# A change to a kernel

A Trainium2 kernel in Tile. Each change is traced through the code before it is run; then its result is given, and at the end why.

## The inputs

From the reference program:

~~~python
D_MODEL = 1024
BATCH = 1
SEQ = 1024
DEPTH = 1
MEM_LEN = 256
EPS = 1e-6
SSD_HEADS = 16
SSD_HEAD_DIM = 64
SSD_INNER = SSD_HEADS * SSD_HEAD_DIM
SSD_GROUPS = 2
SSD_STATE = 128
SSD_CONV = 4
SSD_CHUNK = 128
SSD_CONV_DIM = SSD_INNER + 2 * SSD_GROUPS * SSD_STATE
DT_MIN = 0.001
DT_MAX = 0.1
GMLP_GROUPS = 8
GMLP_INNER = 1024
GMLP_GROUP_DIM = GMLP_INNER // GMLP_GROUPS
GMLP_CHUNK = 128
XA_HEADS = 4
XA_HEAD_DIM = 256
XA_INNER = XA_HEADS * XA_HEAD_DIM
N_BRANCH = 3
BRANCH_WIDTH = 1024
IN_DIM = SSD_INNER + SSD_CONV_DIM + SSD_HEADS + 2 * GMLP_INNER + XA_INNER + N_BRANCH * D_MODEL
PEER_HEADS = 8
PEER_N_KEYS = 128
PEER_N_EXPERTS = PEER_N_KEYS * PEER_N_KEYS
PEER_QUERY_DIM = 256
PEER_HALF = PEER_QUERY_DIM // 2
PEER_TOPK = 16
PEER_TOKEN_BLOCK = 128
kernel_name = 'hybrid_ssd_gmlp_memxattn_peer'
_first_inputs = setup_inputs
_narrow_inputs = setup_inputs
~~~

The reference program's inputs, by name, type and shape:

~~~text
x: float32 [1, 1024, 1024]
mem: float32 [1, 256, 1024]
ln_mix: float32 [1, 1024]
w_in: float32 [1, 1024, 8720]
conv_w: float32 [1, 4, 1536]
conv_b: float32 [1, 1536]
dt_bias: float32 [1, 16]
a_log: float32 [1, 16]
d_skip: float32 [1, 16]
ssd_norm: float32 [1, 1024]
gmlp_norm: float32 [1, 1024]
w_spatial: float32 [1, 8, 128, 128]
b_spatial: float32 [1, 8, 128]
ln_mem: float32 [1, 1024]
w_mem_kv: float32 [1, 1024, 2048]
w_branch: float32 [1, 3, 1024, 1024]
w_out: float32 [1, 1024, 1024]
ln_ffn: float32 [1, 1024]
w_peer_q: float32 [1, 1024, 2048]
peer_keys: float32 [1, 8, 2, 128, 128]
peer_u: float32 [1, 16384, 1024]
peer_v: float32 [1, 16384, 1024]
ln_final: float32 [1024]
~~~

## The kernel

This version passes the check below. Parts that the changes do not touch are left out, as marked.

~~~python
from bisect import bisect_right
from contextlib import ExitStack, nullcontext
import concourse.bass as bass
import concourse.tile as tile
from concourse import mybir
from concourse._compat import with_exitstack
F32 = mybir.dt.float32
F32R = mybir.dt.float32r
BF16 = mybir.dt.bfloat16
I32 = mybir.dt.int32
U32 = mybir.dt.uint32
AF = mybir.ActivationFunctionType
ALU = mybir.AluOpType
AX = mybir.AxisListType
P = 128
D = 1024
KD = D // P
SEQ = 1024
T = 512
TT = T // P
BLOCKS = ((0, 256), (256, 512), (768, 256))
DENSE = 1
ROW0 = (0, 128, 768, 896)
EPS = 1e-6
NEG = -3.0e38
H_SSD = 16
HD = 64
NXBC = 12
MEM = 256
H_XA = 4
HEADS = 8
TOPK = 16
SLOTS = HEADS * TOPK
NI = 128
GRP = 6
GCH = 4
NDP = 22
STG = 32
AHEAD = 8
NG = 7
POOL_G = 3
LAG = 2
RATE_ROUTING, RATE_MIXER = (1.0, 0.3), (1.5, 0.5)
RATE_LAST = 0.5
ACT_SPILL = 56
FILL_ROUTING = (2, 3)
NQ_GATHER = 4
QUADS_GAP = 8
GATE_SPILL = 2
LO_MIXER, LO_DENSE = 0.34, 0.3
FA_XBC, FA_U, FA_Q, FA_G = 0, 12, 20, 28
FB_Z, FB_V = 0, 2
PK_LN_MIX, PK_GMLP, PK_LN_MEM, PK_CONVB, PK_CONVW, PK_SSD, PK_FFN = 0, 8, 16, 24, 36, 84, 92
RW_DTB, RW_ALOG, RW_DSK = 0, 16, 32
@with_exitstack
def layer_kernel(ctx, tc, a, out_d):
    nc = tc.nc
    const = ctx.enter_context(tc.tile_pool(name="const", bufs=1))
    gat = ctx.enter_context(tc.tile_pool(name="gat", bufs=1))
    wts = ctx.enter_context(tc.tile_pool(name="wts", bufs=3))
    actp = ctx.enter_context(tc.tile_pool(name="actp", bufs=4))
    sml = ctx.enter_context(tc.tile_pool(name="sml", bufs=2))
    psum = ctx.enter_context(tc.tile_pool(name="psum", bufs=4, space=bass.MemoryType.PSUM))
    drm = ctx.enter_context(tc.tile_pool(name="drm", bufs=1, space=bass.MemoryType.DRAM))
    mix = ExitStack()
    big = mix.enter_context(tc.tile_pool(name="big", bufs=2))
    tmp = mix.enter_context(tc.tile_pool(name="tmp", bufs=4))
    x_d = a["x"]
    def mm_ps():
        return psum.tile([P, 512], F32, tag="mm", name="mm_ps")
    def tp_ps():
        return psum.tile([P, 512], F32, tag="tp", name="tp_ps", bufs=2)
    def a16(dt=F32):
        return actp.tile([P, 4096], dt, tag="t16", name="a16")
    def b16(dt=F32):
        return big.tile([P, 4096], dt, tag="t16", name="b16")
    def t2(dt=F32):
        return tmp.tile([P, 512], dt, tag="t2", name="t2")
    def d2(dp, dt=F32):
        return dp.tile([P, T], dt, tag="d2", name="d2", bufs=NDP)
    def junk():
        return tmp.tile([P, D], BF16, tag="t2", name="junk")
    def col(v, n):
        return v[:, n:n + 1]
    ident = const.tile([P, P], F32, name="ident")
# ... lines 86 to 88 left out
    identb = const.tile([P, P], BF16, name="identb")
    nc.vector.tensor_copy(identb, ident)
    ones = const.tile([P, P], F32, name="ones")
    nc.vector.memset(ones, 1.0)
    triu = const.tile([P, P], F32, name="triu")
    nc.gpsimd.affine_select(out=triu, in_=ones, pattern=[[1, P]], compare_op=ALU.is_ge,
                            fill=0.0, base=0, channel_multiplier=-1)
    maskb = const.tile([P, P], BF16, name="maskb")
    iota = const.tile([P, P], F32, name="iota")
# ... lines 98 to 103 left out
    iota4 = const.tile([P, 16, 4], BF16, name="iota4")
    nc.gpsimd.iota(iota4, pattern=[[1, 16], [0, 4]], base=0, channel_multiplier=0,
                   allow_small_or_imprecise_dtypes=True)
    pk = const.tile([P, 100], F32, name="pk")
    nc.sync.dma_start(pk, a["packed"])
    rows = const.tile([P, 48], F32, name="rows")
    nc.sync.dma_start(rows, a["rows"].to_broadcast([P, 48]))
    a_neg = const.tile([P, 16], F32, name="a_neg")
    nc.scalar.activation(a_neg, rows[:, RW_ALOG:RW_ALOG + 16], AF.Exp)
    nc.vector.tensor_scalar(a_neg, a_neg, -1.0, None, op0=ALU.mult)
    carry = const.tile([P, NXBC, 3], F32, name="carry")
    prev = const.tile([P, D], F32, name="prev")
    x2_d = drm.tile([SEQ, D], F32, name="x2_d")
    xn_d = drm.tile([T, D], F32, name="xn_d")
    kv_d = drm.tile([P, 4096], F32, name="kv_d")
    NSP = ACT_SPILL
    act_d = drm.tile([NSP, P, T], F32, name="act_d")
    gate_d = [drm.tile([3 * KD, P, n], F32, name=f"gate_d{t}") for t, n in BLOCKS]
    g_d = drm.tile([T // STG, P, NI * STG], F32, name="g_d")
    def rstd_of(ss, n, tg=""):
        v = sml.tile([P, n], F32, tag="rs_v" + tg, name="rs_v")
        nc.vector.tensor_scalar(v, ss, 1.0 / D, EPS, op0=ALU.mult, op1=ALU.add)
        s = sml.tile([P, n], F32, tag="rs_s" + tg, name="rs_s")
        nc.scalar.activation(s, v, AF.Sqrt)
        r = sml.tile([P, n], F32, tag="rs_r" + tg, name="rs_r")
        nc.vector.reciprocal(r, s)
        nc.vector.tensor_tensor(r, r, v, op=ALU.mult)
        nc.vector.tensor_tensor(s, s, r, op=ALU.add)
        nc.vector.tensor_scalar(s, s, 0.5, None, op0=ALU.mult)
        nc.vector.reciprocal(r, s)
        return r
    def sumsq(dst, src, junk):
        nc.scalar.activation(junk, src, AF.Square, accum_out=dst)
    def split(hi, lo, src, eng=None):
        return (nc.scalar.copy(hi, src),
                (eng or nc.vector).tensor_tensor(lo, src, hi.bitcast(F32), op=ALU.subtract))
    marks, rate = [], [0.0]
    lo_dve, share = [0], [0.0]
    in_mix = [True]
    def unit(src, n=D, k=KD):
        prio = tc.cur_priority
        if in_mix[0] and len(marks) % 4 == 3:
            raw = tmp.tile([P, D], F32, tag="raw4", name="raw", bufs=1)
        else:
            raw = wts.tile([P, D], F32, tag="raw", name="raw")
        dst = raw[:, :n]
        if len(src.shape) == 3:
            dst = dst.rearrange("p (k c) -> p k c", k=src.shape[1])
        nc.sync.dma_start(dst, src)
        hi = wts.tile([P, D], F32R, tag="whi", name="whi")
        lo = wts.tile([P, D], F32R, tag="wlo", name="wlo")
        share[0] += lo_dve[0]
        on_dve = share[0] >= 1
        share[0] -= on_dve
        if on_dve or n < D:
            first, second = split(hi[:, :n], lo[:, :n], raw[:, :n], nc.vector if on_dve else nc.gpsimd)
        else:
            first = nc.scalar.copy(hi, raw)
            for h in (slice(0, n // 2), slice(n // 2, n)):
                second = nc.gpsimd.tensor_tensor(lo[:, h], raw[:, h], hi[:, h].bitcast(F32), op=ALU.subtract)
        marks.append((prio, first, marks[-1][2] if on_dve and marks else second, rate[0]))
        return (hi[:, :n].rearrange("p (k c) -> p k c", k=k), lo[:, :n].rearrange("p (k c) -> p k c", k=k))
    def mm3(ps, l_hi, l_lo, r_hi, r_lo, start, stop):
        nc.tensor.matmul(ps, lhsT=l_hi, rhs=r_hi, start=start, stop=False)
        nc.tensor.matmul(ps, lhsT=l_hi, rhs=r_lo, start=False, stop=False)
        nc.tensor.matmul(ps, lhsT=l_lo, rhs=r_hi, start=False, stop=stop)
    def feat(src, act, ps=None):
        hi, lo = unit(src)
        if ps is None:
            ps = mm_ps()[:, :act[0].shape[-1]]
        for k in range(KD):
            mm3(ps, hi[:, k, :], lo[:, k, :], act[0][:, k, :], act[1][:, k, :], k == 0, k == KD - 1)
        return ps
    def tok(src, act):
        nt = act[0].shape[-1] // P
        pss = [mm_ps() for _ in range(nt)]
        for kk in range(4):
            hi, lo = unit(src[kk], k=2)
            for t in range(nt):
                for j in range(2):
                    k = kk * 2 + j
                    s = slice(t * P, (t + 1) * P)
                    mm3(pss[t], act[0][:, k, s], act[1][:, k, s], hi[:, j, :], lo[:, j, :],
                        k == 0, k == KD - 1)
        return pss
    def act_tiles(n=T, of=a16):
        if n <= T // 2:
            t = of(F32R)
            return tuple(t[:, j * KD * n:(j + 1) * KD * n].rearrange("p (k t) -> p k t", k=KD) for j in range(2))
        return (a16(F32R).rearrange("p (k t) -> p k t", k=KD), a16(F32R).rearrange("p (k t) -> p k t", k=KD))
    def transposed(dst, src, t):
        ts = slice(t * P, (t + 1) * P)
        for k4 in range(2):
            ps = tp_ps()
            for j in range(4):
                k = k4 * 4 + j
                nc.tensor.transpose(ps[:, j * P:(j + 1) * P], src[:, k * P:(k + 1) * P], ident)
            split(dst[0][:, k4 * 4:k4 * 4 + 4, ts], dst[1][:, k4 * 4:k4 * 4 + 4, ts],
                  ps.rearrange("p (j t) -> p j t", j=4))
    def mem_norm():
        m_tok = b16().rearrange("p (t d) -> p t d", t=4)
        nc.sync.dma_start(m_tok[:, 0:2, :], a["mem"].rearrange("(t p) d -> p t d", p=P))
        ss = sml.tile([P, 2], F32, tag="ssm", name="ss")
        for t in range(2):
            sumsq(col(ss, t), m_tok[:, t, :], m_tok[:, 2 + t, :])
        r = rstd_of(ss, 2)
        for t in range(2):
            nc.vector.tensor_scalar(m_tok[:, t, :], m_tok[:, t, :], col(r, t), None, op0=ALU.mult)
        mT = a16(F32R)
        hi = mT[:, 0:2048].rearrange("p (k m) -> p k m", k=KD)
        lo = mT[:, 2048:4096].rearrange("p (k m) -> p k m", k=KD)
        for k in range(KD):
            ps = tp_ps()
            for t in range(2):
                nc.tensor.transpose(ps[:, t * P:(t + 1) * P], m_tok[:, t, k * P:(k + 1) * P], ident)
            g = col(pk, PK_LN_MEM + k)
            nc.scalar.activation(hi[:, k, :], ps[:, 0:256], AF.Copy, scale=g)
            nc.vector.scalar_tensor_tensor(lo[:, k, :], ps[:, 0:256], g, hi[:, k, :].bitcast(F32),
                                           op0=ALU.mult, op1=ALU.subtract)
        return hi, lo
    def mem_kv(mT):
        for f in range(8):
            ps = feat(a["kv_a"][f], mT)
# ... lines 227 to 236 left out
    def x_norm(b):
        t0, T = BLOCKS[b]
        TT = T // P
        x_sb = b16()[:, :TT * D].rearrange("p (t d) -> p t d", t=TT)
        ss = sml.tile([P, TT], F32, tag="ssx", name="ss")
        for t in range(TT):
            nc.sync.dma_start(x_sb[:, t, :], x_d[t0 + t * P:t0 + (t + 1) * P, :])
            sumsq(col(ss, t), x_sb[:, t, :], junk())
        r = rstd_of(ss, TT)
        for t in range(TT):
            nc.vector.tensor_scalar(x_sb[:, t, :], x_sb[:, t, :], col(r, t), None, op0=ALU.mult)
        return x_sb
    def x_turn(x_sb, gains):
        TT = x_sb.shape[1]
        hT = act_tiles(TT * P)
        for k in range(KD):
            ps = tp_ps()
            for t in range(TT):
                nc.tensor.transpose(ps[:, t * P:(t + 1) * P], x_sb[:, t, k * P:(k + 1) * P], ident)
            g = col(pk, gains + k)
            nc.scalar.activation(hT[0][:, k, :], ps[:, :TT * P], AF.Copy, scale=g)
            nc.vector.scalar_tensor_tensor(hT[1][:, k, :], ps[:, :TT * P], g, hT[0][:, k, :].bitcast(F32),
                                           op0=ALU.mult, op1=ALU.subtract)
        return hT
    def conv_tile(b, f, hT, dst, turned):
        T = hT[0].shape[-1]
        ps = feat(a["win_a"][FA_XBC + f], hT)
        cw = PK_CONVW + f * 4
        ac = t2()[:, :T]
        nc.scalar.activation(ac, ps, AF.Identity, bias=col(pk, PK_CONVB + f), scale=col(pk, cw + 3))
        if b > 0:
            nc.vector.scalar_tensor_tensor(ac[:, 0:3], ps[:, 0:3], col(pk, cw + 3), carry[:, f, :],
                                           op0=ALU.mult, op1=ALU.add)
        for j in range(3):
            s = 3 - j
            nc.vector.scalar_tensor_tensor(ac[:, s:T], ps[:, 0:T - s], col(pk, cw + j), ac[:, s:T],
                                           op0=ALU.mult, op1=ALU.add)
        if b + 1 < len(BLOCKS):
            nc.vector.tensor_scalar(carry[:, f, :], ps[:, T - 3:T], col(pk, cw), col(pk, PK_CONVB + f),
                                    op0=ALU.mult, op1=ALU.add)
            for j in (1, 2):
                nc.vector.scalar_tensor_tensor(carry[:, f, 0:3 - j], ps[:, T - 3 + j:T], col(pk, cw + j),
                                               carry[:, f, 0:3 - j], op0=ALU.mult, op1=ALU.add)
        src = ac if dst is None else dst
        nc.scalar.activation(src, ac, AF.Silu)
        if turned is not None:
            tp = tp_ps()
            for c in range(T // P):
                nc.tensor.transpose(tp[:, c * P:(c + 1) * P], src[:, c * P:(c + 1) * P], ident)
            nc.scalar.copy(turned, tp[:, :T].rearrange("p (c d) -> p c d", c=T // P))
    def sigmoid_gate(sg, hT, n, f):
        nc.scalar.activation(sg, feat(a["win_a"][FA_G + n * 8 + f], hT), AF.Sigmoid)
    def mixer(b, hT, lmt=None):
        t0, T = BLOCKS[b]
        TT = T // P
        NS = 16 * TT
        def tT():
            return t2()[:, :T]
        compact = b == len(BLOCKS) - 1
        main = b16()
        xy = main[:, :TT * D].rearrange("p (c d) -> p c d", c=TT)
        for f in range(4):
            conv_tile(b, f, hT, None, xy[:, :, f * P:(f + 1) * P])
            yield "conv"
        bc = main[:, 2048:] if compact else a16()
        tok0 = 4 * T if compact else 2048
        bcT = bc[:, 0:4 * T].rearrange("p (f t) -> p f t", f=4)
        btok = bc[:, tok0:tok0 + TT * 256].rearrange("p (c n) -> p c n", c=TT)
        nsm = [0]
        def s64():
            o = (tok0 + TT * 256 if compact else 3072) + NS * nsm[0]
            nsm[0] += 1
            return bc[:, o:o + NS].rearrange("p (c h) -> p c h", c=TT)
        hi, lo = unit(a["w_dt"], n=128)
        fps = mm_ps()[:, :T]
        for k in range(KD):
            mm3(fps[0:16, :], hi[:, k, :], lo[:, k, :], hT[0][:, k, :], hT[1][:, k, :], k == 0, k == KD - 1)
        dtT = tT()
        nc.scalar.copy(dtT[0:16, :], fps[0:16, :])
        conv_tile(b, 4, hT, None, xy[:, :, 4 * P:5 * P])
        yield "conv"
        dps = tp_ps()
        for t in range(TT):
            nc.tensor.transpose(dps[:, t * 16:(t + 1) * 16], dtT[0:16, t * P:(t + 1) * P], ident[0:16, 0:16])
        dr = s64()
        nc.vector.tensor_tensor(dr, dps[:, 0:NS].rearrange("p (c h) -> p c h", c=TT),
                                rows[:, None, RW_DTB:RW_DTB + 16].to_broadcast([P, TT, 16]), op=ALU.add)
        e = s64()
        nc.scalar.activation(e, dr, AF.Abs)
        nc.scalar.activation(e, e, AF.Exp, scale=-1.0)
        q = s64()
        nc.vector.tensor_scalar(q, e, 2.0, None, op0=ALU.add)
        nc.vector.reciprocal(q, q)
        nc.vector.tensor_tensor(q, q, e, op=ALU.mult)
        q2 = s64()
# ... lines 332 to 362 left out
        for f in (5, 6, 7):
            conv_tile(b, f, hT, None, xy[:, :, f * P:(f + 1) * P])
            yield "conv"
        def gate(n, f):
            sg = tT()
            if b > 0:
                nc.sync.dma_start(sg, gate_d[b][n * KD + f])
            else:
                sigmoid_gate(sg, hT, n, f)
            return sg
# ... lines 373 to 439 left out
        for j in range(2):
            yield "gap"
            pss = tok(a["win_b"][FB_Z + j], hT)
            for t in range(TT):
                zt = t2()
                nc.scalar.activation(zt, pss[t], AF.Silu)
                ys = xy[:, t, j * 512:(j + 1) * 512]
                nc.vector.tensor_tensor(ys, ys, zt, op=ALU.mult)
        ss = sml.tile([P, TT], F32, tag="ss", name="ss")
        for t in range(TT):
            sumsq(col(ss, t), xy[:, t, :], junk())
        r = rstd_of(ss, TT)
        for t in range(TT):
            nc.vector.tensor_scalar(xy[:, t, :], xy[:, t, :], col(r, t), None, op0=ALU.mult)
        vg = (main[:, 2048:] if compact else b16()[:, :TT * D]).rearrange("p (t d) -> p t d", t=TT)
        ss2 = sml.tile([P, 2, TT], F32, tag="ss2", name="ss2")
        for j in range(2):
            pss = tok(a["win_b"][FB_V + j], hT)
            for t in range(TT):
                vs = vg[:, t, j * 512:(j + 1) * 512]
                nc.scalar.activation(vs, pss[t], AF.Gelu_apprx_tanh)
                sumsq(ss2[:, j, t:t + 1], vs, junk()[:, 0:512])
        yield "gap"
        yT = x_turn(xy, PK_SSD)
        merged = (main if compact else b16())[:, :KD * T].rearrange("p (k t) -> p k t", k=KD)
        def branch(n, yT):
            for f in range(KD):
                if f % 2:
                    yield "gap"
                sg = gate(n, f)
                pp = feat(a["br_a"][n * 8 + f], yT)
                if n == 0:
                    nc.vector.tensor_tensor(merged[:, f, :], sg, pp, op=ALU.mult)
                else:
                    nc.vector.tensor_tensor(sg, sg, pp, op=ALU.mult)
                    nc.gpsimd.tensor_tensor(merged[:, f, :], merged[:, f, :], sg, op=ALU.add)
        yield from branch(0, yT)
        ss = sml.tile([P, TT], F32, tag="ss", name="ss")
# ... lines 478 to 482 left out
        yT = act_tiles(T)
        def gated(g):
            up = feat(a["win_a"][FA_U + g], hT)
            ug = tT()
            nc.scalar.activation(ug, up, AF.Gelu_apprx_tanh)
            return ug
        def spatial(g):
            wsp = sml.tile([P, P], F32, tag="w128", name="wsp", bufs=4)
            nc.sync.dma_start(wsp, a["w_spT"][g])
            nc.gpsimd.affine_select(out=wsp, in_=wsp, pattern=[[1, P]], compare_op=ALU.is_ge,
                                    fill=0.0, base=0, channel_multiplier=-1)
            return wsp
        ug_next, wsp_next = gated(0), spatial(0)
        for g in range(8):
# ... lines 497 to 502 left out
            for c in range(TT):
                nc.tensor.matmul(mp[:, c * P:(c + 1) * P], lhsT=vg[:, c, g * P:(g + 1) * P], rhs=wsp,
                                 start=True, stop=True)
            bs = sml.tile([P, P], F32, tag="w128", name="bs", bufs=4)
            nc.sync.dma_start(bs, a["b_spatial"][g:g + 1, :].to_broadcast([P, P]))
            m1 = tT()
            nc.vector.scalar_tensor_tensor(m1.rearrange("p (c t) -> p c t", c=TT), mp.rearrange("p (c t) -> p c t", c=TT),
                                           col(pk, PK_GMLP + g), bs[:, None, :].to_broadcast([P, TT, P]),
                                           op0=ALU.mult, op1=ALU.add)
            nc.gpsimd.tensor_tensor(m1, m1, ug, op=ALU.mult)
            split(yT[0][:, g, :], yT[1][:, g, :], m1)
        yield from branch(1, yT)
        kv = b16()
        nc.sync.dma_start(kv, kv_d)
        kT = kv[:, 0:2048].rearrange("p (f m) -> p f m", f=8)
        vm = kv[:, 2048:4096].rearrange("p (t d) -> p t d", t=2)
        yT = act_tiles(T)
        def query(h):
            qs = []
            for j in range(2):
                qp = feat(a["win_a"][FA_Q + 2 * h + j], hT)
                qt = tT()
                nc.scalar.activation(qt, qp, AF.Copy, scale=1.0 / 16.0)
                qs.append(qt)
            return qs
        def attend(h, qs):
            prs = []
            for t2_ in range(TT // 2):
                sp = mm_ps().rearrange("p (u m) -> p u m", u=2)
                for u in range(2):
                    t = t2_ * 2 + u
                    for j in range(2):
                        nc.tensor.matmul(sp[:, u, :], lhsT=qs[j][:, t * P:(t + 1) * P], rhs=kT[:, 2 * h + j, :],
                                         start=(j == 0), stop=(j == 1))
                mx = sml.tile([P, 2], F32, tag="mx", name="mx")
                nc.vector.tensor_reduce(mx, sp, axis=AX.X, op=ALU.max, negate=True)
                pr = t2().rearrange("p (u m) -> p u m", u=2)
                sm = sml.tile([P, 2], F32, tag="sm", name="sm")
                for u in range(2):
                    nc.scalar.activation(pr[:, u, :], sp[:, u, :], AF.Exp, bias=col(mx, u), accum_out=col(sm, u))
                nc.vector.reciprocal(sm, sm)
                nc.vector.tensor_tensor(pr, pr, sm[:, :, None].to_broadcast([P, 2, 256]), op=ALU.mult)
                prs.append(pr)
            return prs
        def turn_probs(prs):
            if compact:
                both = tp_ps()
                pT = [both[:, 0:T], both[:, T:2 * T]]
            else:
                pT = [tp_ps()[:, :T], tp_ps()[:, :T]]
            for t in range(TT):
                for j in range(2):
                    nc.tensor.transpose(pT[j][:, t * P:(t + 1) * P], prs[t // 2][:, t % 2, j * P:(j + 1) * P], ident)
            pTs = []
            for j in range(2):
                p_sb = tT()
                (nc.vector.tensor_copy if j else nc.scalar.copy)(p_sb, pT[j])
                pTs.append(p_sb)
            return pTs
        def values(h, pTs):
            for f in range(2):
                op = mm_ps()[:, :T]
                for j in range(2):
                    nc.tensor.matmul(op, lhsT=vm[:, j, h * 256 + f * P:h * 256 + (f + 1) * P], rhs=pTs[j],
                                     start=(j == 0), stop=(j == 1))
                split(yT[0][:, 2 * h + f, :], yT[1][:, 2 * h + f, :], op)
        prs = attend(0, query(0))
        for h in range(1, H_XA):
            yield "gap"
# ... lines 572 to 576 left out
        yield "gap"
        values(H_XA - 1, pTs)
        yield "attended"
        x2 = (main[:, 2048:] if compact else b16()[:, :TT * D]).rearrange("p (t d) -> p t d", t=TT)
        nc.sync.dma_start(x2, x_d[t0:t0 + T, :].rearrange("(t p) d -> p t d", p=P))
        yield from branch(2, yT)
        yield "gap"
        mT = act_tiles(T)
        for k in range(KD):
            split(mT[0][:, k, :], mT[1][:, k, :], merged[:, k, :])
        ss2 = sml.tile([P, 2, TT], F32, tag="ss2", name="ss2")
        for j in range(2):
            pss = tok(a["out_b"][j], mT)
            for t in range(TT):
                xs = x2[:, t, j * 512:(j + 1) * 512]
                nc.vector.tensor_tensor(xs, pss[t], xs, op=ALU.add)
                sumsq(ss2[:, j, t:t + 1], xs, junk()[:, 0:512])
        ss = sml.tile([P, TT], F32, tag="ss", name="ss")
        nc.vector.tensor_tensor(ss, ss2[:, 0, :], ss2[:, 1, :], op=ALU.add)
        r = rstd_of(ss, TT)
        for t in range(TT):
            nc.sync.dma_start(x2_d[t0 + t * P:t0 + (t + 1) * P, :], x2[:, t, :])
        yield "gap"
        if b == DENSE:
            for t in range(TT):
                nc.vector.tensor_scalar(x2[:, t, :], x2[:, t, :], col(r, t), None, op0=ALU.mult)
            yield "normed"
            yield x_turn(x2, PK_FFN)
            return
        for j in range(2):
            js = slice(j * 512, (j + 1) * 512)
            frow = t2()
            nc.sync.dma_start(frow, a["ln_ffn"][:, js].to_broadcast([P, 512]))
            for t in range(TT):
                nc.vector.scalar_tensor_tensor(x2[:, t, js], x2[:, t, js], col(r, t), frow, op0=ALU.mult, op1=ALU.mult)
        yield "normed"
        xnT = act_tiles(T)
        for t in range(TT):
            n = ROW0.index(t0) + t
            nc.sync.dma_start(xn_d[n * P:(n + 1) * P, :], x2[:, t, :])
            transposed(xnT, x2[:, t, :], t)
        yield xnT
    def routing(xnT, rt, gt, eid=None, ij=None, beside=lambda: None):
        T = xnT[0].shape[-1]
        TT = T // P
        NK = 16 * TT
        U = 16 * NK
# ... lines 624 to 627 left out
        cand = rt[:, 7 * U // 2:7 * U // 2 + 112 * TT].rearrange("p (t c) -> p t c", t=TT)
        qp = feat(a["pq_a"][0], xnT)
        for h in range(HEADS):
            topv = sml.tile([P, TT, 2, 16], F32, tag="topv", name="topv")
            topi = sml.tile([P, TT, 2, 16], F32, tag="topi", name="topi")
            for i in range(2):
                l = 2 * h + i
                qt = t2()[:, :T]
                nc.scalar.copy(qt, qp)
                if l + 1 < 2 * HEADS:
                    qp = feat(a["pq_a"][l + 1], xnT)
                ky = sml.tile([P, P], F32, tag="w128", name="ky", bufs=4)
# ... lines 640 to 646 left out
                ti = sml.tile([P, TT, 16], U32, tag="ti", name="ti")
                for t in range(TT):
# ... lines 649 to 652 left out
                    s2 = sml.tile([P, P], F32, tag="s2", name="s2")
# ... lines 654 to 664 left out
            bp = sml.tile([P, TT, 16], U32, tag="bp", name="bp")
            for t in range(TT):
# ... lines 667 to 670 left out
                c2 = sml.tile([P, 112], F32, tag="s2", name="c2")
# ... lines 672 to 675 left out
            pf = sml.tile([P, 5, NK], F32, tag="pf", name="pf", bufs=1)
            pi = sml.tile([P, 3, NK], U32, tag="pi", name="pi", bufs=1)
# ... lines 678 to 682 left out
            ab = sml.tile([P, 2, NK], BF16, tag="ab", name="ab")
# ... lines 684 to 709 left out
            mx = sml.tile([P, 2, TT], F32, tag="gm", name="gm")
# ... lines 711 to 717 left out
    def final_rows(tt, acc):
        rs = slice(ROW0[tt], ROW0[tt] + P)
        row = gat.tile([P, D], F32, tag="held", name="row", bufs=1)
        out = gat.tile([P, D], F32, tag=f"g4{NG - 1}", name="fin", bufs=1)
        ss = sml.tile([P, 1], F32, tag="ssg", name="ssf", bufs=1)
        sumsq(ss, acc, out)
        r = rstd_of(ss, 1, "g")
        nc.sync.dma_start(row, a["ln_final"].to_broadcast([P, D]))
        nc.vector.scalar_tensor_tensor(out, acc, r, row, op0=ALU.mult, op1=ALU.mult)
        nc.sync.dma_start(out_d[rs, :], out)
    def held(src):
        stage = gat.tile([P, D], F32, tag="held", name="stage", bufs=1)
        nc.sync.dma_start(stage, src)
        ps = psum.tile([P, D], F32, tag="row", name="row_ps", bufs=1)
        nc.scalar.copy(ps, stage)
        return ps
    def gathered(tt, eid, gt):
        def slot(k, half):
            return tt * SLOTS + (half * SLOTS + k) / 2
        def rows_of(table, k, half):
            n = slot(k, half)
            m0, m1 = pace(n), pace(n, LAG)
            if m0:
                tc.cur_priority = m0[0]
            g = gat.tile([P, D], F32, tag=f"g4{k % slots(n)}", name="g4", bufs=1)
            with (tc.issue_after(m0[2].ins) if m0 else nullcontext()):
                nc.gpsimd.indirect_dma_start(out=g, out_offset=None, in_=a[table],
                                             in_offset=bass.IndirectOffsetOnAxis(ap=eid[:, k:k + 1], axis=0))
            if m0:
                tc.cur_priority = m1[0]
            return g, m1
        yield slot(0, 0)
        xn = held(xn_d[tt * P:(tt + 1) * P, :])
        w = gat.tile([P, SLOTS], F32, tag="dots", name="dots", bufs=2)
        for k in range(SLOTS):
            yield slot(k, 0)
            g, m1 = rows_of("u", k, 0)
            nc.vector.scalar_tensor_tensor(g, g, 1.0, xn, op0=ALU.mult, op1=ALU.mult, accum_out=col(w, k))
        with (tc.issue_after(m1[1].ins) if m1 else nullcontext()):
            nc.scalar.activation(w, w, AF.Gelu_apprx_tanh)
        nc.vector.tensor_tensor(w, w, gt, op=ALU.mult)
        acc = held(x2_d[ROW0[tt]:ROW0[tt] + P, :])
        for k in range(SLOTS):
            yield slot(k, 1)
# ... lines 762 to 764 left out
    def gate_matrix(ij, gt):
        nq = [0]
        for t in range(TT):
            tp = tp_ps()
            wide = gat.tile([P, D], F32, tag=f"g4{NG - 1}", name="wide", bufs=1)[:, 0:2 * P].rearrange("p (n s) -> p n s", n=2)
            nc.vector.tensor_copy(wide, ij[:, :, t, :])
            for n, v in enumerate((wide[:, 1, :], gt[:, t, :], wide[:, 0, :])):
                nc.tensor.transpose(tp[:, n * P:(n + 1) * P], v, ident)
            tr = sml.tile([P, P], F32, tag="tr", name="tr", bufs=2)
            nc.scalar.copy(tr, tp[:, P:2 * P])
            for s in range(P // STG):
                stage = b16().rearrange("p (i t) -> p i t", t=STG)
                for q in range(STG // 4):
                    m0 = s * STG + q * 4
                    quad = gat.tile([P, D], F32, tag=f"g4{NQ_GATHER + nq[0] % (NG - NQ_GATHER)}", name="quad", bufs=1)
                    nq[0] += 1
                    quad = quad.rearrange("p (n t i) -> p n t i", n=2, t=4)
                    for n in (1, 0):
                        nc.vector.tensor_tensor(quad[:, n], iota[:, None, :].to_broadcast([P, 4, P]),
                                                tp[:, 2 * n * P + m0:2 * n * P + m0 + 4, None].to_broadcast([P, 4, P]),
                                                op=ALU.is_equal)
                    oj, oi = quad[:, 0], quad[:, 1]
                    nc.gpsimd.tensor_tensor(oi[:, 0:POOL_G], oi[:, 0:POOL_G],
                                            tr[:, m0:m0 + POOL_G, None].to_broadcast([P, POOL_G, P]), op=ALU.mult)
                    for u in range(POOL_G, 4):
                        nc.scalar.activation(oi[:, u], oi[:, u], AF.Copy, scale=tr[:, m0 + u:m0 + u + 1])
                    ps = mm_ps()
                    for u in range(4):
                        nc.tensor.matmul(ps[:, u * P:(u + 1) * P], lhsT=oj[:, u, :], rhs=oi[:, u, :],
                                         start=True, stop=True)
                    nc.scalar.copy(stage[:, :, q * 4:q * 4 + 4].rearrange("p i t -> p t i"),
                                   ps.rearrange("p (t i) -> p t i", t=4))
                    if q == STG // 4 - 1:
                        nc.sync.dma_start(g_d[t * (P // STG) + s], stage.rearrange("p i t -> p (i t)"))
                    yield
    def dense(b, xnT, dp, acts):
        NQ = T // STG
# ... lines 802 to 804 left out
        ss2 = sml.tile([P, 2, TT], F32, tag="ssd", name="ss2", bufs=1)
        made, weighed, loaded = [len(acts)], [0], [0]
        ws = {}
        def more():
            if made[0] < NI:
                i = made[0]
                if i in spilled:
                    act = d2(dp)
                    nc.sync.dma_start(act, act_d[spilled[i]])
                    acts.append(act)
                else:
                    acts.append(dense_act(i, xnT, dp))
                made[0] += 1
        def load_g():
            g = loaded[0]
            if g < NI // GCH:
                nc.sync.dma_start(gb[:, g % 2], g_d[:, :, g * GCH * STG:(g + 1) * GCH * STG].rearrange("q p c -> p q c"))
                loaded[0] += 1
# ... lines 823 to 864 left out
        row = wts.tile([P, D], F32, tag="raw", name="row")
        nc.sync.dma_start(row, a["ln_final"].to_broadcast([P, D]))
        ss = sml.tile([P, TT], F32, tag="ss", name="ss")
        nc.vector.tensor_tensor(ss, ss2[:, 0, :], ss2[:, 1, :], op=ALU.add)
        r = rstd_of(ss, TT, "d")
        for t in range(TT):
            nc.vector.scalar_tensor_tensor(acc[:, t, :], acc[:, t, :], col(r, t), row, op0=ALU.mult, op1=ALU.mult)
            nc.sync.dma_start(out_d[b + t * P:b + (t + 1) * P, :], acc[:, t, :])
    def dense_act(i, xnT, dp, act=None, ps=None):
        ps = feat(a["uT_a"][i], xnT, ps or tp_ps())
        act = d2(dp) if act is None else act
        nc.scalar.activation(act, ps, AF.Gelu_apprx_tanh)
        return act
    eid = gat.tile([P, TT, SLOTS], I32, tag="eid", name="eid", bufs=1)
    gate = gat.tile([P, TT, SLOTS], F32, tag="gate", name="gate", bufs=1)
    ij_dense = gat.tile([P, 2, TT, SLOTS], BF16, tag="ijd", name="ij_dense", bufs=1)
    gate_dense = gat.tile([P, TT, SLOTS], F32, tag="gated", name="gate_dense", bufs=1)
    def until(m, label):
        while next(m) != label:
            pass
# ... lines 885 to 887 left out
    def fill(count, dp=None):
        for _ in range(count):
            if todo:
                i, n = todo.pop(0)
                act = d2(dp) if dp else tmp.tile([P, T], F32, tag="sp", name="sp", bufs=2)
                nc.sync.dma_start(act_d[n], dense_act(i, held_xT[0], None, act, mm_ps()))
    due, early_units, units = [0.0], [], []
    def pace(n, lag=0):
        if n < due[-1]:
            return early_units[bisect_right(due, min(n + lag * .5, due[-2])) - 1]
        n0 = due[-1]
        return units[min(int((n - n0) * len(units) / (TT * SLOTS - n0)) + lag, len(units) - 1)]
    def slots(n):
        return NQ_GATHER if due[-1] > n >= n_gate[0] else NG
    def all_gathers():
        for t in range(TT):
            yield from gathered(t, eid[:, t], gate[:, t])
    gathers, n_next, n_gate = all_gathers(), [0], [TT * SLOTS]
    seen = [0]
    def queue_gathers(last=False):
        for m in marks[seen[0]:]:
            if m[3] > 0:
                early_units.append(m)
                due.append(due[-1] + m[3])
        seen[0] = len(marks)
        if last:
            units.extend(marks[m_dense:m_last])
        prio = tc.cur_priority
        while n_next[0] is not None and (last or n_next[0] < due[-1] - 1):
            n_next[0] = next(gathers, None)
        tc.cur_priority = prio
    mT = mem_norm()
# ... lines 920 to 922 left out
    for b in range(1, len(BLOCKS)):
        until(now, "attended")
        x_sb = x_norm(b)
        until(now, "normed")
        hT = x_turn(x_sb, PK_LN_MIX)
        early = [(n, f) for n in (1, 2, 0) for f in range(KD)]
        shared = []
        nxt = mixer(b, hT, shared)
        for _ in range(4):
            until(nxt, "conv")
        xnT = next(now)
        if b - 1 == DENSE:
            held_xT.append(xnT)
        def spill(count):
            for _ in range(count):
                n, f = early.pop(0)
                T = hT[0].shape[-1]
                sgt = t2()[:, :T]
                sigmoid_gate(sgt, hT, n, f)
                nc.sync.dma_start(gate_d[b][n * KD + f], sgt)
        def beside():
            until(nxt, "conv")
            spill(GATE_SPILL)
            if held_xT:
                fill(FILL_ROUTING[0])
        rate[0] = RATE_ROUTING[b - 1]
        shared.append(b16())
        if b - 1 == DENSE:
            routing(xnT, shared[0], gate_dense, ij=[ij_dense[:, n] for n in range(2)], beside=beside)
        else:
            routing(xnT, shared[0][:, 0:2048], gate[:, 0:2], eid[:, 0:2], beside=beside)
        lo_dve[0] = LO_MIXER if b == 1 else 0
        rate[0] = RATE_MIXER[b - 1]
        now = nxt
        chunks = hT[0].shape[-1] // P
        for _ in range(chunks):
            until(nxt, "chunk")
            spill(KD // chunks)
    queue_gathers()
    n_gate[0] = n_next[0]
    quads = gate_matrix(ij_dense, gate_dense)
    gates_done = False
    for label in now:
        if label == "gap":
            for _ in range(QUADS_GAP):
                if next(quads, 0) == 0:
                    gates_done = True
            if gates_done:
                fill(1)
        elif label == "attended":
            for _ in quads:
                pass
        elif not isinstance(label, str):
            xnT = label
    rate[0] = RATE_LAST
    routing(xnT, b16()[:, 0:2048], gate[:, 2:4], eid[:, 2:4], beside=lambda: fill(FILL_ROUTING[1]))
    mix.close()
    in_mix[0] = False
    dp = ctx.enter_context(tc.tile_pool(name="dp", bufs=1, reuse_waits="tile"))
    fill(len(todo), dp)
    acts = [dense_act(i, held_xT[0], dp, None, mm_ps()) for i in range(AHEAD)]
    rate[0] = 0
    m_dense = len(marks)
    lo_dve[0] = LO_DENSE
    dense(BLOCKS[DENSE][0], held_xT[0], dp, acts)
    m_last = len(marks)
    queue_gathers(last=True)
_OUTS = [((1, 1024, 1024), 'float32')]
def kernel(**inputs):
# ... lines 992 to 997 left out
    def cols(v):
        return v.reshape(-1, P).T
    def by_feature(w):
        n = w.shape[1] // P
        return w.reshape(KD, P, n, P).transpose(2, 1, 0, 3).reshape(n, P, D)
    def by_rows(w):
        n = w.shape[1] // 512
        return w.reshape(4, 2, P, n, 512).transpose(3, 0, 2, 1, 4).reshape(n, 4, P, D)
# ... lines 1006 to 1034 left out
    for name, v in lay.items():
        v = _np.ascontiguousarray(v)
        arrays[f"in_{name}_dram"] = v
        args[name] = nc.dram_tensor(f"in_{name}_dram", v.shape, _mybir.dt.from_np(v.dtype), kind="ExternalInput").ap()
    outs = []
    for n, (shape, dtype) in enumerate(_OUTS):
        dt = _mybir.dt.from_np(_np.dtype(dtype))
        outs.append(nc.dram_tensor(f"out_{n}_dram", shape, dt, kind="ExternalOutput").ap())
# ... lines 1043 to 1047 left out
~~~

## The check

Each version is built for the chip and then run in the instruction-level simulator with its race detector on. The run must end, and the outputs must be finite and agree with the reference within bounds. A version can fail by a data race, a semaphore race, a deadlock, NaN or inf, wrong values, a read of memory that it has not written, or a refusal by the build. The simulator fills memory that was never written with NaN and refuses most reads of bytes that still belong to an earlier tile. Tile gives a tile its slot at its first write; tiles of one tag take their slots in the order in which the code first writes them, while other ready work may be reordered; a deadlock over slots is found when the kernel is built.

## Change 1, to the kernel above

~~~diff
--- before.py
+++ after.py
@@ -18,9 +18,9 @@
 SEQ = 1024
 T = 512
 TT = T // P
-BLOCKS = ((0, 256), (256, 512), (768, 256))
+BLOCKS = ((0, 384), (384, 512), (896, 128))
 DENSE = 1
-ROW0 = (0, 128, 768, 896)
+ROW0 = (0, 128, 256, 896)
 EPS = 1e-6
 NEG = -3.0e38
 H_SSD = 16
@@ -40,10 +40,10 @@
 NG = 7
 POOL_G = 3
 LAG = 2
-RATE_ROUTING, RATE_MIXER = (1.0, 0.3), (1.5, 0.5)
-RATE_LAST = 0.5
-ACT_SPILL = 56
-FILL_ROUTING = (2, 3)
+RATE_ROUTING, RATE_MIXER = (0.8, 0.4), (1.5, 0.6)
+RATE_LAST = 1.2
+ACT_SPILL = 48
+FILL_ROUTING = (2, 2)
 NQ_GATHER = 4
 QUADS_GAP = 8
 GATE_SPILL = 2
@@ -140,7 +140,9 @@
     marks, rate = [], [0.0]
     lo_dve, share = [0], [0.0]
     in_mix = [True]
-    def unit(src, n=D, k=KD):
+    def plain(act):
+        return not isinstance(act, tuple)
+    def unit(src, n=D, k=KD, whole=False):
         prio = tc.cur_priority
         if in_mix[0] and len(marks) % 4 == 3:
             raw = tmp.tile([P, D], F32, tag="raw4", name="raw", bufs=1)
@@ -150,6 +152,9 @@
         if len(src.shape) == 3:
             dst = dst.rearrange("p (k c) -> p k c", k=src.shape[1])
         nc.sync.dma_start(dst, src)
+        if whole:
+            marks.append((prio, None, None, rate[0]))
+            return raw[:, :n].rearrange("p (k c) -> p k c", k=k)
         hi = wts.tile([P, D], F32R, tag="whi", name="whi")
         lo = wts.tile([P, D], F32R, tag="wlo", name="wlo")
         share[0] += lo_dve[0]
@@ -168,29 +173,48 @@
         nc.tensor.matmul(ps, lhsT=l_hi, rhs=r_lo, start=False, stop=False)
         nc.tensor.matmul(ps, lhsT=l_lo, rhs=r_hi, start=False, stop=stop)
     def feat(src, act, ps=None):
+        if plain(act):
+            w = unit(src, whole=True)
+            ps = mm_ps()[:, :act.shape[-1]]
+            for k in range(KD):
+                nc.tensor.matmul(ps, lhsT=w[:, k, :], rhs=act[:, k, :], start=k == 0, stop=k == KD - 1)
+            return ps
         hi, lo = unit(src)
         if ps is None:
             ps = mm_ps()[:, :act[0].shape[-1]]
         for k in range(KD):
             mm3(ps, hi[:, k, :], lo[:, k, :], act[0][:, k, :], act[1][:, k, :], k == 0, k == KD - 1)
         return ps
+    def tokens_of(act):
+        return (act if plain(act) else act[0]).shape[-1]
+    def part(act, *at):
+        return act[at] if plain(act) else (act[0][at], act[1][at])
+    def settle(dst, src):
+        if plain(dst):
+            nc.scalar.copy(dst, src)
+        else:
+            split(dst[0], dst[1], src)
     def tok(src, act):
-        nt = act[0].shape[-1] // P
+        nt = tokens_of(act) // P
         pss = [mm_ps() for _ in range(nt)]
         for kk in range(4):
-            hi, lo = unit(src[kk], k=2)
+            if plain(act):
+                w = unit(src[kk], k=2, whole=True)
+            else:
+                hi, lo = unit(src[kk], k=2)
             for t in range(nt):
                 for j in range(2):
                     k = kk * 2 + j
                     s = slice(t * P, (t + 1) * P)
+                    if plain(act):
+                        nc.tensor.matmul(pss[t], lhsT=act[:, k, s], rhs=w[:, j, :], start=k == 0, stop=k == KD - 1)
+                        continue
                     mm3(pss[t], act[0][:, k, s], act[1][:, k, s], hi[:, j, :], lo[:, j, :],
                         k == 0, k == KD - 1)
         return pss
-    def act_tiles(n=T, of=a16):
-        if n <= T // 2:
-            t = of(F32R)
-            return tuple(t[:, j * KD * n:(j + 1) * KD * n].rearrange("p (k t) -> p k t", k=KD) for j in range(2))
-        return (a16(F32R).rearrange("p (k t) -> p k t", k=KD), a16(F32R).rearrange("p (k t) -> p k t", k=KD))
+    def act_tiles(n):
+        parts = [a16(F32 if n == P else F32R)[:, :KD * n].rearrange("p (k t) -> p k t", k=KD) for _ in range(1 if n == P else 2)]
+        return parts[0] if n == P else tuple(parts)
     def transposed(dst, src, t):
         ts = slice(t * P, (t + 1) * P)
         for k4 in range(2):
@@ -198,8 +222,7 @@
             for j in range(4):
                 k = k4 * 4 + j
                 nc.tensor.transpose(ps[:, j * P:(j + 1) * P], src[:, k * P:(k + 1) * P], ident)
-            split(dst[0][:, k4 * 4:k4 * 4 + 4, ts], dst[1][:, k4 * 4:k4 * 4 + 4, ts],
-                  ps.rearrange("p (j t) -> p j t", j=4))
+            settle(part(dst, slice(None), slice(k4 * 4, k4 * 4 + 4), ts), ps.rearrange("p (j t) -> p j t", j=4))
     def mem_norm():
         m_tok = b16().rearrange("p (t d) -> p t d", t=4)
         nc.sync.dma_start(m_tok[:, 0:2, :], a["mem"].rearrange("(t p) d -> p t d", p=P))
@@ -254,12 +277,14 @@
             for t in range(TT):
                 nc.tensor.transpose(ps[:, t * P:(t + 1) * P], x_sb[:, t, k * P:(k + 1) * P], ident)
             g = col(pk, gains + k)
-            nc.scalar.activation(hT[0][:, k, :], ps[:, :TT * P], AF.Copy, scale=g)
+            nc.scalar.activation((hT if plain(hT) else hT[0])[:, k, :], ps[:, :TT * P], AF.Copy, scale=g)
+            if plain(hT):
+                continue
             nc.vector.scalar_tensor_tensor(hT[1][:, k, :], ps[:, :TT * P], g, hT[0][:, k, :].bitcast(F32),
                                            op0=ALU.mult, op1=ALU.subtract)
         return hT
     def conv_tile(b, f, hT, dst, turned):
-        T = hT[0].shape[-1]
+        T = tokens_of(hT)
         ps = feat(a["win_a"][FA_XBC + f], hT)
         cw = PK_CONVW + f * 4
         ac = t2()[:, :T]
@@ -307,10 +332,13 @@
             o = (tok0 + TT * 256 if compact else 3072) + NS * nsm[0]
             nsm[0] += 1
             return bc[:, o:o + NS].rearrange("p (c h) -> p c h", c=TT)
-        hi, lo = unit(a["w_dt"], n=128)
+        w_dt = unit(a["w_dt"], n=128, whole=plain(hT))
         fps = mm_ps()[:, :T]
         for k in range(KD):
-            mm3(fps[0:16, :], hi[:, k, :], lo[:, k, :], hT[0][:, k, :], hT[1][:, k, :], k == 0, k == KD - 1)
+            if plain(hT):
+                nc.tensor.matmul(fps[0:16, :], lhsT=w_dt[:, k, :], rhs=hT[:, k, :], start=k == 0, stop=k == KD - 1)
+            else:
+                mm3(fps[0:16, :], w_dt[0][:, k, :], w_dt[1][:, k, :], hT[0][:, k, :], hT[1][:, k, :], k == 0, k == KD - 1)
         dtT = tT()
         nc.scalar.copy(dtT[0:16, :], fps[0:16, :])
         conv_tile(b, 4, hT, None, xy[:, :, 4 * P:5 * P])
@@ -451,7 +479,7 @@
         r = rstd_of(ss, TT)
         for t in range(TT):
             nc.vector.tensor_scalar(xy[:, t, :], xy[:, t, :], col(r, t), None, op0=ALU.mult)
-        vg = (main[:, 2048:] if compact else b16()[:, :TT * D]).rearrange("p (t d) -> p t d", t=TT)
+        vg = (main[:, 2048:2048 + TT * D] if compact else b16()[:, :TT * D]).rearrange("p (t d) -> p t d", t=TT)
         ss2 = sml.tile([P, 2, TT], F32, tag="ss2", name="ss2")
         for j in range(2):
             pss = tok(a["win_b"][FB_V + j], hT)
@@ -510,7 +538,7 @@
                                            col(pk, PK_GMLP + g), bs[:, None, :].to_broadcast([P, TT, P]),
                                            op0=ALU.mult, op1=ALU.add)
             nc.gpsimd.tensor_tensor(m1, m1, ug, op=ALU.mult)
-            split(yT[0][:, g, :], yT[1][:, g, :], m1)
+            settle(part(yT, slice(None), g), m1)
         yield from branch(1, yT)
         kv = b16()
         nc.sync.dma_start(kv, kv_d)
@@ -527,21 +555,23 @@
             return qs
         def attend(h, qs):
             prs = []
-            for t2_ in range(TT // 2):
+            for t2_ in range((TT + 1) // 2):
+                pair = range(min(2, TT - 2 * t2_))
+                n2 = len(pair)
                 sp = mm_ps().rearrange("p (u m) -> p u m", u=2)
-                for u in range(2):
+                for u in pair:
                     t = t2_ * 2 + u
                     for j in range(2):
                         nc.tensor.matmul(sp[:, u, :], lhsT=qs[j][:, t * P:(t + 1) * P], rhs=kT[:, 2 * h + j, :],
                                          start=(j == 0), stop=(j == 1))
                 mx = sml.tile([P, 2], F32, tag="mx", name="mx")
-                nc.vector.tensor_reduce(mx, sp, axis=AX.X, op=ALU.max, negate=True)
+                nc.vector.tensor_reduce(mx[:, 0:n2], sp[:, 0:n2], axis=AX.X, op=ALU.max, negate=True)
                 pr = t2().rearrange("p (u m) -> p u m", u=2)
                 sm = sml.tile([P, 2], F32, tag="sm", name="sm")
-                for u in range(2):
+                for u in pair:
                     nc.scalar.activation(pr[:, u, :], sp[:, u, :], AF.Exp, bias=col(mx, u), accum_out=col(sm, u))
-                nc.vector.reciprocal(sm, sm)
-                nc.vector.tensor_tensor(pr, pr, sm[:, :, None].to_broadcast([P, 2, 256]), op=ALU.mult)
+                nc.vector.reciprocal(sm[:, 0:n2], sm[:, 0:n2])
+                nc.vector.tensor_tensor(pr[:, 0:n2], pr[:, 0:n2], sm[:, 0:n2, None].to_broadcast([P, n2, 256]), op=ALU.mult)
                 prs.append(pr)
             return prs
         def turn_probs(prs):
@@ -565,7 +595,7 @@
                 for j in range(2):
                     nc.tensor.matmul(op, lhsT=vm[:, j, h * 256 + f * P:h * 256 + (f + 1) * P], rhs=pTs[j],
                                      start=(j == 0), stop=(j == 1))
-                split(yT[0][:, 2 * h + f, :], yT[1][:, 2 * h + f, :], op)
+                settle(part(yT, slice(None), 2 * h + f), op)
         prs = attend(0, query(0))
         for h in range(1, H_XA):
             yield "gap"
@@ -577,13 +607,13 @@
         yield "gap"
         values(H_XA - 1, pTs)
         yield "attended"
-        x2 = (main[:, 2048:] if compact else b16()[:, :TT * D]).rearrange("p (t d) -> p t d", t=TT)
+        x2 = (main[:, 2048:2048 + TT * D] if compact else b16()[:, :TT * D]).rearrange("p (t d) -> p t d", t=TT)
         nc.sync.dma_start(x2, x_d[t0:t0 + T, :].rearrange("(t p) d -> p t d", p=P))
         yield from branch(2, yT)
         yield "gap"
         mT = act_tiles(T)
         for k in range(KD):
-            split(mT[0][:, k, :], mT[1][:, k, :], merged[:, k, :])
+            settle(part(mT, slice(None), k), merged[:, k, :])
         ss2 = sml.tile([P, 2, TT], F32, tag="ss2", name="ss2")
         for j in range(2):
             pss = tok(a["out_b"][j], mT)
@@ -617,7 +647,7 @@
             transposed(xnT, x2[:, t, :], t)
         yield xnT
     def routing(xnT, rt, gt, eid=None, ij=None, beside=lambda: None):
-        T = xnT[0].shape[-1]
+        T = tokens_of(xnT)
         TT = T // P
         NK = 16 * TT
         U = 16 * NK
@@ -740,7 +770,7 @@
             if m0:
                 tc.cur_priority = m0[0]
             g = gat.tile([P, D], F32, tag=f"g4{k % slots(n)}", name="g4", bufs=1)
-            with (tc.issue_after(m0[2].ins) if m0 else nullcontext()):
+            with (tc.issue_after(m0[2].ins) if m0[2] else nullcontext()):
                 nc.gpsimd.indirect_dma_start(out=g, out_offset=None, in_=a[table],
                                              in_offset=bass.IndirectOffsetOnAxis(ap=eid[:, k:k + 1], axis=0))
             if m0:
@@ -753,7 +783,7 @@
             yield slot(k, 0)
             g, m1 = rows_of("u", k, 0)
             nc.vector.scalar_tensor_tensor(g, g, 1.0, xn, op0=ALU.mult, op1=ALU.mult, accum_out=col(w, k))
-        with (tc.issue_after(m1[1].ins) if m1 else nullcontext()):
+        with (tc.issue_after(m1[1].ins) if m1[1] else nullcontext()):
             nc.scalar.activation(w, w, AF.Gelu_apprx_tanh)
         nc.vector.tensor_tensor(w, w, gt, op=ALU.mult)
         acc = held(x2_d[ROW0[tt]:ROW0[tt] + P, :])
@@ -936,7 +966,7 @@
         def spill(count):
             for _ in range(count):
                 n, f = early.pop(0)
-                T = hT[0].shape[-1]
+                T = tokens_of(hT)
                 sgt = t2()[:, :T]
                 sigmoid_gate(sgt, hT, n, f)
                 nc.sync.dma_start(gate_d[b][n * KD + f], sgt)
@@ -950,32 +980,29 @@
         if b - 1 == DENSE:
             routing(xnT, shared[0], gate_dense, ij=[ij_dense[:, n] for n in range(2)], beside=beside)
         else:
-            routing(xnT, shared[0][:, 0:2048], gate[:, 0:2], eid[:, 0:2], beside=beside)
+            routing(xnT, shared[0], gate[:, 0:3], eid[:, 0:3], beside=beside)
         lo_dve[0] = LO_MIXER if b == 1 else 0
         rate[0] = RATE_MIXER[b - 1]
         now = nxt
-        chunks = hT[0].shape[-1] // P
+        chunks = tokens_of(hT) // P
         for _ in range(chunks):
             until(nxt, "chunk")
             spill(KD // chunks)
     queue_gathers()
     n_gate[0] = n_next[0]
     quads = gate_matrix(ij_dense, gate_dense)
-    gates_done = False
     for label in now:
         if label == "gap":
             for _ in range(QUADS_GAP):
-                if next(quads, 0) == 0:
-                    gates_done = True
-            if gates_done:
-                fill(1)
+                next(quads, None)
+            fill(1)
         elif label == "attended":
             for _ in quads:
                 pass
         elif not isinstance(label, str):
             xnT = label
     rate[0] = RATE_LAST
-    routing(xnT, b16()[:, 0:2048], gate[:, 2:4], eid[:, 2:4], beside=lambda: fill(FILL_ROUTING[1]))
+    routing(xnT, b16()[:, 0:2048], gate[:, 3:4], eid[:, 3:4], beside=lambda: fill(FILL_ROUTING[1]))
     mix.close()
     in_mix[0] = False
     dp = ctx.enter_context(tc.tile_pool(name="dp", bufs=1, reuse_waits="tile"))
~~~

### Trace

1. The hunks, in order.
- Constants: `BLOCKS` becomes 384/512/128 tokens, `ROW0` follows, and the rates, `ACT_SPILL` and `FILL_ROUTING` change.
- `plain` and `unit(whole=True)`: returns the F32 `raw` tile and marks `(prio, None, None, rate)`.
- `feat`, `tokens_of`, `part`, `settle`, `tok`: single F32 matmuls when the activation is not a tuple.
- `act_tiles(n)`: one F32 `a16` at n = 128, otherwise two F32R `a16` tiles. The earlier single-tile packing for n <= 256 is gone. Tag `t16` of `actp`, `bufs=4`.
- `transposed`, `x_turn`, `conv_tile`, `w_dt`: both forms.
- `vg` and `x2` compact slices are bounded to `TT * D`.
- `attend` handles an odd TT. `settle` is used in gMLP, values and mT.
- `rows_of`/`gathered` test `m0[2]` and `m1[1]`.
- Routing gets `shared[0]` whole, `gate[:, 0:3]`, then `gate[:, 3:4]`. The gap loop always calls `fill(1)`.

2. Row bookkeeping. Block 0 gives `ROW0.index(0) + t` = 0, 1, 2; block 2 gives `ROW0.index(896)` = 3. `xn_d` has T = 512 rows, so row tile 3 ends at 512. `eid[:, 0:3]` and `eid[:, 3:4]` cover the four tiles. Dense writes rows 384 to 895 and `final_rows` writes 0 to 383 and 896 to 1023. Every output row has one writer.

3. Shapes at 384. `xy` takes 3*1024 = 3072 of 4096. `bcT` takes 4*384 = 1536, and `btok` runs from 2048 to 2816, below the `s64` base of 3072. NS is 48, less than the 64 that a 512-token block uses. In routing, U = 16*48 = 768 and `cand` runs from 2688 to 3024 of 4096; the old 2048-column slice would have been short, and the new call passes the whole tile. These close.

4. Shapes at 128. Compact `main`: `xy` 0:1024, `bc` from 2048 with 512 + 256 columns and small tiles of 16. `vg` and `x2` are 2048:3072, so `rearrange` with t = 1 fits. `both[:, T:2*T]` is 128:256. Nothing overruns.

5. `attend` with TT = 3: trips are t2_ = 0 with u = 0, 1 and t2_ = 1 with u = 0 only. Is `sp[:, 1]` or `pr[:, 1]` read unwritten on the second trip? The reduce takes `sp[:, 0:n2]`, the multiply `pr[:, 0:n2]`, and `turn_probs` reads `prs[t // 2][:, t % 2]` for t = 2, which is u = 0. No unwritten read follows. With TT = 1 the one trip has n2 = 1.

6. Plain matmuls: `raw` is F32 from DMA and `act` is an F32 `a16`, so both operands are F32; `start` at k = 0 and `stop` at k = 7 form one group in its own `mm` tile. Legal, and accurate enough.

7. Marks holding None: `issue_after` is skipped when `m0[2]` is None. `marks[-1][2] if on_dve` could pass on a None only after a plain unit; before dense, eight `dense_act` units with tuple operands follow. Harmless on the printed lines.

8. `actp` slots, four of tag `t16`, for block 0: mem `mT` 1 + hT0 2 + `bc` 1 = 4. Then hT0 2 + yT 2 once `bc` has finished. Then mT 2 after hT0 is done. These fit.

9. The handover to block 1. At `"normed"`, `hT = x_turn(x_sb, PK_LN_MIX)` takes two slots, since block 1 has 512 tokens. Four `until(nxt, "conv")` run conv tiles 0 to 3 and stop before `bc`. `xnT = next(now)` runs `xnT = act_tiles(T)` with T = 384, which now takes two slots; at 256 tokens it took one. All four slots are held: hT1 hi/lo and xnT0 hi/lo.

10. Who asks next? `routing(..., beside=beside)` steps `nxt`. Mixer(1) is not compact, so `bc = ... else a16()`, a fifth live tile. Resuming from conv 3 does `w_dt` and conv 4; the following resume writes `dr = s64()`, the first write into `bc`. In the old version the count here was 2 + 1 + 1 = 4; now it is 2 + 2 + 1 = 5.

11. Can one of the four be freed first? hT1 is read by the mixer's later conv tiles, z, v, u and q, all after `bc`, so it cannot. xnT0 is read by `feat(a["pq_a"][l + 1], xnT)` for l up to 14, that is until head 7. The call of `beside` is on a left-out line, but eight conv yields remain after the first four (12 tiles in all) and there are eight heads, which points to one call per head. `bc` would then be wanted near head 1 while xnT0 has about twelve feats to go.

12. Could the scheduler run those feats ahead and free xnT0? Each one writes an `mm` tile and its result leaves through `qt = t2()`; both tags are first written in code order, `mm` and `t2` with four slots each. Meanwhile `dr` waits for `bc`, so `dps` keeps one of two `tp` slots. Conv tiles 8 to 11 fill `bcT` through `dst`: each `nc.scalar.activation(src, ac, AF.Silu)` waits for `bc` while its `ac` holds a `t2` slot. Four such tiles hold all four. The left-out lines also build decay sums from the `s64` tiles, and a PSUM tile first written from those would stop every later tile of its tag.

13. If conv 8 to 11 lie between `dr` and conv 5, they occupy heads 1 to 4 and the next `qt` has no `t2` slot: `qp` is never evacuated, later pq feats never run, xnT0 is never released and `bc` never starts. If they come last, a way through depends on lines 332 to 362, which are left out. The cycle is bc → xnT0 → pq feats → `t2`/`mm`/`tp` → bc.

14. Later handover: block 2 is compact, so hT2 1 + xnT1 2 + yT 1 = 4. It fits, and is reached only after the above.

15. Forecast. Values, shapes and unwritten reads close. The single strong fault is the fifth `actp` tile at the block 0 to block 1 handover, whose slot waits on routing work that stands behind it in the other tags. The build is expected to find this slot deadlock; the remaining doubt is the order of the left-out lines.

Verdict before the run: it deadlocks (chance of passing: 14 in 100).

### Result

The version deadlocked.

~~~text
DeadlockException: Deadlock detected!
Tile row_15126 (needed by I-15140, InstDMACopy from kernel.py::755) is waiting for a slot of tag 'held' of pool 'gat' (bufs=1); all of that tag's slots are held by stage_14482.
Tile row_ps_14484 (needed by I-14485, InstTensorCopy from kernel.py::762) is waiting for a slot of tag 'row' of pool 'psum' (bufs=1); all of that tag's slots are held by row_ps_13837.
Tile ky_6482 (needed by I-6483, InstDMACopy from kernel.py::670) is waiting for a slot of tag 'w128' of pool 'sml' (bufs=4); all of that tag's slots are held by ky_5885, ky_5947, ky_6191, ky_6253.
Tile a16_5368 (needed by I-5704, InstTensorTensor from kernel.py::350) is waiting for a slot of tag 't16' of pool 'actp' (bufs=4); all of that tag's slots are held by a16_4866, a16_4867, a16_5117, a16_5118.
Tile mm_ps_6120 (needed by I-6121, InstMatmult from kernel.py::172) is waiting for a slot of tag 'mm' of pool 'psum' (bufs=4); all of that tag's slots are held by mm_ps_5860, mm_ps_5922, mm_ps_6036, mm_ps_6085.
Tile whi_6328 (needed by I-6330, InstTensorCopy from kernel.py::166) is waiting for a slot of tag 'whi' (without tag= or offset=, a tile's tag is its name) of pool 'wts' (bufs=3); all of that tag's slots are held by whi_6115, whi_6161, whi_6223.
Tile raw_6512 (needed by I-6513, InstDMACopy from kernel.py::154) is waiting for a slot of tag 'raw' (without tag= or offset=, a tile's tag is its name) of pool 'wts' (bufs=3); all of that tag's slots are held by raw_6326, raw_6369, raw_6404.
Tile raw_6695 (needed by I-6696, InstDMACopy from kernel.py::154) is waiting for a slot of tag 'raw4' of pool 'tmp' (bufs=1); all of that tag's slots are held by raw_6450.
If the tiles on a line above must be live at the same time, raise bufs= for their tag or give some of them another tag.
  line 1070, in kernel: with _tile.TileContext(nc, schedule_with_timeline_sim=True) as tc:
~~~

## Trying a fix

Steps 9 and 10 found it: `a16_5368`, wanted by I-5704, is the fifth `t16` tile, `bc`; `a16_4866`/`4867` are hT1 and `a16_5117`/`5118` xnT0. Block 0's `xnT` must take one slot; the change's own plain F32 form does that without enlarging `actp`.

~~~diff
--- before.py
+++ after.py
@@ -641,5 +641,5 @@
                 nc.vector.scalar_tensor_tensor(x2[:, t, js], x2[:, t, js], col(r, t), frow, op0=ALU.mult, op1=ALU.mult)
         yield "normed"
-        xnT = act_tiles(T)
+        xnT = a16()[:, :KD * T].rearrange("p (k t) -> p k t", k=KD)
         for t in range(TT):
             n = ROW0.index(t0) + t
~~~

The handover now counts hT1 2, xnT0 1 and `bc` 1, which fits four slots; 8*384 = 3072 columns fit one tile. `transposed`, `feat` and `tokens_of` already take a plain tile, and block 2 keeps its form. Plain marks drop some `issue_after` edges of the early gathers, which then follow priority, data and slots. The remaining doubt is that reordering, the later handover and the left-out lines, which the first deadlock may have hidden. Chance of passing: 70 in 100.

The patched version passed the check.

The pass shows that the patch, which gives block 0's `xnT` one slot, removes the deadlock, and that no later handover or left-out line hid another; the patched version was not run on a chip. The patch cures the fault for the check. It gives up the `F32R` hi/lo products in block 0's routing and the `issue_after` edges taken from the marks of its `pq_a` units, and those units no longer take `whi` and `wlo` tiles. No run tested these apart from the slot count. Block sizes and the interleaving of the generators stay.

## Why change 1 failed

A tile takes its slot at its first write, and tiles of one tag take theirs in code order; a waiter moves only when a holder's last use has run. The first two parts of the rule come from the check's description. Before the change, `act_tiles` packed both halves of 256 tokens into one tile, so the handover held 2 + 1 + 1.

On a chip. The build stops while the instructions are being ordered, so no program exists and nothing reaches a chip.

The trace in hindsight. The forecast was right. Steps 9 to 11 decided it.

Steps 11, 12 and 13 rested partly on left-out lines: one `beside` per head, the place of conv tiles 8 to 11, and the decay sums. The conditional ending in step 13, a `qt` without a `t2` slot, is not confirmed: the message names no `t2` or `tp` wait, but waits on `mm`, `w128`, `whi`, `raw` and `raw4` among others.

Step 13's doubt about a way through is settled for the failing version: the build found none. The patched version keeps the block sizes and shape edits of steps 2 to 5, so those closings hold in the check. It also carries the plain products of step 6 to 384 columns, and puts marks without instructions into routing of block 0, where step 7's guards serve as well. Step 7 leaves out that `lo_dve[0]` keeps `LO_MIXER` through the routing of block 1, where plain units of block 2 stand between tuple units, so that a None can be passed on there too; the test of `m0[2]` covers it.

To carry over. When a change makes a value take more tiles of a tag, as here when a block grows and its activation no longer packs into one, recount that tag's live tiles at each handover between interleaved generators, including the tile that the next generator writes first. Then check whether every holder's last use stands behind the waiter, for example through its data, through another full tag or through the code order in which another tag's tiles are first written.
